# A change to a kernel

A Trainium2 kernel in Tile for eight cores. Each change is traced through the code before it is run; then its result is given, and at the end why.

## The inputs

From the reference program:

~~~python
D_MODEL = 1024
BATCH = 1
SEQ = 256
DEPTH = 2
N_MEM = 256
XA_HEADS = 4
XA_HEAD_DIM = D_MODEL // XA_HEADS
POOL_WINDOWS = (2, 4, 8, 16)
POOL_GROUP_DIM = D_MODEL // 8
POOL_WIDTH = len(POOL_WINDOWS) * POOL_GROUP_DIM
SSM_HEAD_DIM = 64
SSM_INNER = D_MODEL
SSM_HEADS = SSM_INNER // SSM_HEAD_DIM
SSM_GROUPS = 2
SSM_STATE = 128
SSM_CONV = 4
SSM_CHUNK = 128
SSM_GN = SSM_GROUPS * SSM_STATE
SSM_CONV_DIM = SSM_INNER + 2 * SSM_GN
AB_IN = POOL_WIDTH + SSM_INNER + SSM_CONV_DIM + SSM_HEADS
AB_OUT = POOL_WIDTH + SSM_INNER
CONF_DIM = D_MODEL
CONF_KERNEL = 31
SC_DIM = D_MODEL
SC_KERNEL = 3
CD_IN = 2 * CONF_DIM + 3 * SC_DIM
CD_OUT = CONF_DIM + SC_DIM
MLP_HIDDEN = 4 * D_MODEL
N_EVEN = (DEPTH + 1) // 2
N_ODD = DEPTH // 2
RMS_EPS = 1e-6
LN_EPS = 1e-5
kernel_name = 'hybrid_pool_ssd_conformer_shortconv'
~~~

The reference program's inputs, by name, type and shape, before any split over the cores:

~~~text
x: bfloat16 [1, 256, 1024]
mem: bfloat16 [1, 256, 1024]
norm_gains: bfloat16 [2, 6, 1024]
xa_wq: bfloat16 [2, 1024, 1024]
xa_wkv: bfloat16 [2, 1024, 2048]
xa_wo: bfloat16 [2, 1024, 1024]
mlp_w1: bfloat16 [2, 1024, 4096]
mlp_w2: bfloat16 [2, 4096, 1024]
ab_w_in: bfloat16 [1, 1024, 3088]
pool_w: bfloat16 [1, 4, 128, 128]
pool_scale: bfloat16 [1, 512]
ssm_conv_w: bfloat16 [1, 4, 1536]
ssm_conv_b: bfloat16 [1, 1536]
ssm_dt_bias: bfloat16 [1, 16]
ssm_a_log: bfloat16 [1, 16]
ssm_d: bfloat16 [1, 16]
ssm_norm: bfloat16 [1, 1024]
ab_w_out: bfloat16 [1, 1536, 1024]
cd_w_in: bfloat16 [1, 1024, 5120]
conf_dw_w: bfloat16 [1, 31, 1024]
conf_dw_b: bfloat16 [1, 1024]
conf_ln_g: bfloat16 [1, 1024]
conf_ln_b: bfloat16 [1, 1024]
sc_conv_w: bfloat16 [1, 3, 1024]
cd_w_out: bfloat16 [1, 2048, 1024]
~~~

## The kernel

This version passes the check below. Parts that the changes do not touch are left out, as marked.

~~~python
import numpy as np
import ml_dtypes
import concourse.bass as bass
from concourse import mybir
BF = mybir.dt.bfloat16
F32 = mybir.dt.float32
ACT = mybir.ActivationFunctionType
OP = mybir.AluOpType
AX = mybir.AxisListType
ALL = ("core_a", "core_b", "hbm")
PAIR = ("core_a", "core_b")
def input_shard_spec():
# ... lines 13 to 29 left out
def _constants():
# ... lines 31 to 37 left out
    banks = []
# ... lines 39 to 42 left out
def kernel(tc, ins, outs):
    nc = tc.nc
    groups = [list(range(8))]
# ... lines 46 to 48 left out
    half = pid % 2
# ... lines 50 to 53 left out
    V, S, T, G = nc.vector, nc.scalar, nc.tensor, nc.gpsimd
    Q = nc.sync
# ... lines 56 to 58 left out
        tc.tile_pool(name="ps", bufs=6, space=bass.MemoryType.PSUM) as psp,
        tc.tile_pool(name="pf", bufs=2, space=bass.MemoryType.PSUM) as pfp,
        tc.manual_schedule(),
    ):
        def st(shape, dt, name, tag=None):
            return sb.tile(shape, dt, name=name, tag=tag) if tag else sb.tile(shape, dt, name=name)
        def tmp(shape, dt, name):
            n = 4 if dt is F32 else 2
            for d in shape[1:]:
                n *= d
            return tmp_pool.tile(shape, dt, name=name, tag=f"tmp{n}", bufs=6 if n <= 512 else (8 if n <= 1024 else 2))
        def bank(dt=F32):
            return psp.tile([128, 512 if dt is F32 else 1024], dt, name="bank", tag="bank")
        def fbank(dt=F32):
            return pfp.tile([128, 512 if dt is F32 else 1024], dt, name="fbank", tag="fbank")
# ... lines 74 to 79 left out
        ident_t = st([128, 128], BF, "ident_t")
        ident = ident_t[:]
# ... lines 82 to 84 left out
        Q.dma_start(out=xt[0][:], in_=ins["x"][0, 0:128, :])
        S.dma_start(out=ident, in_=id_d[:, :])
        S.dma_start(out=gain_rows[:], in_=ins["norm_gains"][:, :, :].rearrange("l g (k p) -> (l g k) p", p=128))
        Q.dma_start(out=xt[1][:], in_=ins["x"][0, 128:256, :])
        S.dma_start(out=prow[0:48, :], in_=ins["ssm_conv_w"][0].rearrange("t (c p) -> (t c) p", p=128))
        S.dma_start(out=prow[48:60, :], in_=ins["ssm_conv_b"][0].rearrange("(c p) -> c p", p=128))
# ... lines 91 to 94 left out
        Q.dma_start(out=w_a[:, :, 0:64], in_=cols(win, pid * 64, 64))
        Q.dma_start(out=w_a[:, :, 64:66], in_=cols(win, pid * 2 + 3072, 2))
        for i, name in enumerate(("ssm_dt_bias", "ssm_a_log", "ssm_d")):
# ... lines 98 to 103 stand in the diff
            Q.dma_start(out=w_ab[i][:], in_=cols(win, starts[i], 128))
        cst = st([128, 8 * 128], BF, "cst")
        Q.dma_start(out=cst[:], in_=cst_d[:, :])
# ... lines 107 to 109 left out
        pool_m = st([128, 512], BF, "pool_m")
        Q.dma_start(out=pool_m[:], in_=pw_d[bass.ds(quad * 128, 128), :])
        pool_w = st([64, 128], BF, "pool_w")
        Q.dma_start(out=pool_w[:], in_=ins["pool_w"][0, 0])
        w_out = ins["ab_w_out"]
        wo_pool = st([128, 1024], BF, "wo_pool")
        Q.dma_start(out=wo_pool[:], in_=w_out[0, bass.ds(quad * 128, 128), :])
        wo_ssm = st([128, 1024], BF, "wo_ssm")
        Q.dma_start(out=wo_ssm[:], in_=w_out[0, bass.ds(pid * 128 + 512, 128), :])
        mem_t = [st([128, 1024], BF, f"mem{i}") for i in range(2)]
        for i in range(2):
# ... lines 121 to 136 stand in the diff
            if after is not None:
                d, a = t[0:1], after[0:1]
                while len(d.shape) > 2:
# ... lines 140 to 143 left out
        def load(t, src, after=None):
            gate(t, after)
            Q.dma_start(out=t[:], in_=src)
        def load_k(l, after=None):
            wk[l] = st([128, 8, 256], BF, f"wk{l}", "wk")
            load(wk[l], kv[l, :, bass.ds(quad * 256, 256)].rearrange("(k p) c -> p k c", p=128), after)
        def load_q(l, after=None):
            wq[l] = st([128, 8, 256], BF, f"wq{l}", "wq")
            load(wq[l], ins["xa_wq"][l].rearrange("(k p) c -> p k c", p=128), after)
        def load_v(l, after=None):
            wv[l] = st([128, 8, 256], BF, f"wv{l}", "wv")
            load(wv[l], kv[l, :, bass.ds(quad * 256 + 1024, 256)].rearrange("(k p) c -> p k c", p=128), after)
        def load_o(l, after=None):
            wo[l] = st([128, 2, 1024], BF, f"wo{l}", "wo")
            load(wo[l], ins["xa_wo"][l].rearrange("(k p) c -> p k c", p=128), after)
        def load_w1(l, after=None):
            w1[l] = st([128, 8, 512], BF, f"w1_{l}", "w1")
            load(w1[l], ins["mlp_w1"][l].rearrange("(k p) c -> p k c", p=128), after)
        def load_w2(l, i, after=None):
            w2[l, i] = st([128, 2, 1024], BF, f"w2_{l}{i}", f"w2_{i}")
            load(w2[l, i], ins["mlp_w2"][l, 256 * i : 256 * i + 256].rearrange("(k p) c -> p k c", p=128), after)
        def load_cd(i, after=None):
            w_cd[i] = st([128, 8, 128], BF, f"w_cd{i}")
            load(w_cd[i], cols(ins["cd_w_in"], pid * 128 + 1024 * i, 128), after)
        wo_cd = st([128, 2, 1024], BF, "wo_cd")
        def load_cdo(after=None):
            gate(wo_cd, after)
# ... lines 171 to 192 stand in the diff
                sem_no[0] += 1
# ... lines 194 to 200 stand in the diff
            def scatter(dst, src):
                if len(src.shape) == 4:
                    send(dst, src, rearrange="R P S C F -> S P R C F")
                else:
                    send(dst, src, rearrange="R P S F -> S P R F")
            def evac(e, out, in_):
                if e == "A":
                    S.copy(out, in_)
                else:
                    V.tensor_copy(out, in_)
            ones = st([128, 512], BF, "ones")
# ... lines 212 to 215 left out
            eps6, eps5 = eps[:, 0:1], eps[:, 1:2]
# ... lines 217 to 219 left out
            u_pool = st([128, 2, 64], BF, "u_pool")
            xdt = st([128, 640], BF, "xdt")
            G.memset(xdt[:], 0.0)
            vp = st([128, 286], BF, "vp")
# ... lines 224 to 233 left out
            def warm(n):
                for _ in range(n):
                    ps = fbank()
                    T.matmul(ps[:], ones[:, 0:128], ones[:], start=True, stop=True)
            def rsqrt(out, in_, scale, e):
                S.activation(out, in_, ACT.Ln, bias=e, scale=scale)
                S.activation(out, out, ACT.Exp, scale=-0.5)
            hT = st([128, 8, 256], BF, "hT")
            junk = [tmp([128, 1024], BF, f"junk{i}") for i in range(2)]
# ... lines 243 to 246 left out
            warm(8)
            pg = fbank(BF)
            T.transpose(pg[:, 0:96], gain_rows[:], ident_t[0:96, 0:96])
            gains = st([128, 96], F32, "gains")
# ... lines 251 to 256 stand in the diff
                i = (l * 6 + g) * 8
                return gains[:, i : i + 8]
            def gb(ap, n):
                return ap.unsqueeze(2).to_broadcast([128, ap.shape[1], n])
            V.tensor_copy(pall[:], pp[:, 0:62])
            pcol = st([128, 3, 5], F32, "pcol")
            pv = pall[:, 0:60].rearrange("p (t c) -> p c t", c=12)
            for i, c in enumerate((pid, grp + 8, grp + 10)):
# ... lines 265 to 270 stand in the diff
                G.tensor_tensor(
                    dgc[:, 4 * i : 4 * i + 4, :], ident.unsqueeze(1).to_broadcast([128, 4, 128]),
                    gb(pcol[:, i, 0:4], 128), OP.mult,
                )
            dcol = st([128, 1], F32, "dcol")
            for h in range(2):
                r = slice(64 * h, 64 * h + 64)
                G.tensor_copy(dcol[r, :], heads_b[r, 2, h : h + 1])
            dgd = st([128, 128], BF, "dgd")
            G.tensor_scalar(dgd[:], ident, dcol[:], None, OP.mult)
            pairs = [((0, 1), (0, 2)), ((0, 3), (0, 4)), ((0, 5), (1, 0)), ((1, 1), (1, 2)), ((1, 3), (1, 4))]
# ... lines 282 to 300 stand in the diff
            def project(ps, w):
                for k in range(8):
                    T.matmul(ps, w[:, k, :], hT[:, k, :], start=k == 0, stop=k == 7)
# ... lines 304 to 312 left out
            S.activation(e[:], e[:], ACT.Exp, scale=-1.0)
            S.activation(e[:], e[:], ACT.Ln, bias=1.0)
# ... lines 315 to 321 stand in the diff
            V.tensor_copy(dAb[:], dA[:].rearrange("p i h -> p (i h)").unsqueeze(2).to_broadcast([128, 4, 128]))
            xbc = [tmp([128, 256], BF, f"xbc{i}") for i in range(3)]
            def silu(out, ps, bh, name):
# ... lines 325 to 336 left out
            def conv(i):
                ps = bank()
                for k in range(4):
                    T.matmul(ps[:, 0:256], dgc[:, 4 * i + k, :], ups[i][:, k : k + 256], start=k == 0, stop=k == 3)
                silu(xbc[i][:], ps[:, 0:256], phb[:, i : i + 1], f"c{i}")
            in_proj(0, "V")
            in_proj(1, "V")
            cs_ps = bank()
            T.matmul(cs_ps[:, 0:2], tri3[:, 0:128], dA[:, 0, :], start=True, stop=True)
            T.matmul(cs_ps[:, 2:4], ones[:, 0:128], dA[:, 0, :], start=True, stop=False)
# ... lines 347 to 354 stand in the diff
                T.matmul(ps[:, 0:384], dAb[:, h, :], tri3, start=True, stop=False)
                T.matmul(ps[:, 128:384], dAb[:, 2 + h, :], tri2, start=False, stop=False)
                T.matmul(ps[:, 0:384], ident, neg3, start=False, stop=True)
# ... lines 358 to 364 stand in the diff
            for i in range(2):
                V.tensor_tensor(
                    xdt[:, 256 * i : 256 * i + 384].rearrange("p (h c) -> p h c", h=2)[:, :, 0:64],
# ... lines 368 to 413 stand in the diff
                T.matmul(y_ps[:, 128:256], xdt[:, 256 + 128 * h : 384 + 128 * h], M[h][:, 256:384], start=False, stop=False)
            T.matmul(y_ps[:, 0:256], dgd[:], xsT[:], start=False, stop=True)
# ... lines 416 to 439 stand in the diff
                    parts[nm] = st([128, 2, 256], BF, f"{nm}T{l}", f"{nm}T")
                ps = fbank()
# ... lines 442 to 444 left out
            def u_B(l, i, n, e):
                if i == 0 and n == 0:
                    Bt[l] = st([128, 2, 1024], BF, f"B{l}", "Bt")
                ps = fbank()
                for j in range(2):
                    T.matmul(ps[:], parts["v"][:, j, 128 * i : 128 * i + 128], wo[l][:, j, 512 * n : 512 * n + 512], start=j == 0, stop=j == 1)
                evac(e, Bt[l][:, i, 512 * n : 512 * n + 512], ps[:])
            def units(l):
                u = []
                for nm in "kv":
# ... lines 455 to 470 stand in the diff
            for k in range(8):
# ... lines 472 to 538 stand in the diff
                out = ag[b][1]
                if send_r:
                    rsqrt(r_src[:], ps[:, 0:32], 1.0 / 1024, eps6)
                    gather(r_dst, r_src)
                else:
                    v2 = tmp([128, 32], F32, "v2")
                    V.tensor_scalar(v2[:], ps[:, 0:32], 1.0 / 1024, 1e-6, OP.mult, OP.add)
# ... lines 546 to 601 stand in the diff
                s_ps = bank()
# ... lines 603 to 605 left out
                V.tensor_copy(rh[:], r_dst[:, :, bass.ds(half * 16, 16)])
                rc_ps = bank()
                T.matmul(rc_ps[:, 0:2], rh[:].rearrange("p r t -> p (r t)"), pm[:], start=True, stop=True)
# ... lines 609 to 629 stand in the diff
                        for c in range(2):
                            for i in range(2):
                                d = 128 * (4 * p + 2 * c2 + c)
# ... lines 633 to 635 left out
            def part_at(p):
# ... lines 637 to 643 left out
                return ps[:, 0:128].rearrange("p (c t) -> p c t", c=4)
# ... lines 645 to 662 stand in the diff
                    V.tensor_tensor(hid[:, f, :], r[:], r[:], OP.mult)
                src, dst = rs[b]
                def w(f):
                    return w2[l, f // 2][:, f % 2, :]
                acc = [bank() for _ in range(4)]
                for c in range(4):
                    for f in range(3):
                        T.matmul(acc[c][:, 0:256], w(f)[:, 128 * c : 128 * c + 128], hid[:, f, :], start=f == 0, stop=False)
                for c in range(4):
# ... lines 672 to 706 stand in the diff
            S.activation(tg[:], tg[:], ACT.Tanh, scale=0.5)
# ... lines 708 to 718 left out
            vb = tmp([128, 256], BF, "vb")
            vsq = tmp([128, 256], BF, "vsq")
            stat = fbank()
# ... lines 722 to 731 stand in the diff
                        T.matmul(ps_s[:, 0:256], dg3[:, k, :], cp[:, k : k + 256], start=k == 0, stop=k == 2)
# ... lines 733 to 738 left out
# ... lines 739 to 752 stand in the diff
            V.tensor_tensor(var[:], lt[:, 0:2], lt[:, 0:2], OP.mult)
            V.tensor_tensor(var[:], lt[:, 2:4], var[:], OP.subtract)
            V.tensor_scalar(var[:], var[:], 0.0, None, OP.max)
# ... lines 756 to 765 stand in the diff
            T.matmul(lb[:, 0:256], grow[:], dst4[:, 2:4, :].rearrange("p i t -> p (i t)"), start=False, stop=True)
            zh = tmp([128, 256], F32, "zh")
            V.tensor_tensor(zh[:], lr[:, 0:256], vbg[:], OP.mult)
            V.tensor_tensor(zh[:], zh[:], lb[:, 0:256], OP.add)
            tl = tmp([128, 256], F32, "tl")
# ... lines 771 to 777 stand in the diff
                    for c in range(2):
                        d = 128 * (4 * p + 2 * c2 + c)
                        T.matmul(ps[:, 256 * c : 256 * c + 256], wo_cd[:, 0, d : d + 128], cfo[:], start=False, stop=True, skip_group_check=True)
# ... lines 781 to 800 stand in the diff
~~~

## The check

Each version is built for the chip and then run in the instruction-level simulator with its race detector on. The run must end, and the outputs must be finite and agree with the reference within bounds. A version can fail by a data race, a semaphore race, a deadlock, NaN or inf, wrong values, a read of memory that it has not written, or a refusal by the build. The simulator fills memory that was never written with NaN and refuses most reads of bytes that still belong to an earlier tile. Tile gives a tile its slot at its first write; tiles of one tag take their slots in the order in which the code first writes them, while other ready work may be reordered; a deadlock over slots is found when the kernel is built. The race detector takes semaphore waits and drains, with what follows from them, as order. Queue order serves between TensorE's matmuls and transposes, except in the row-tile case below; on another engine it does not order a compute instruction's write after an earlier compute instruction's read, whatever the distance. It also counts as data races, when nothing orders them, two engines on one PSUM bank and 32-partition quadrant, reads included; two matmuls from different row tiles of one tiling mode into one bank and quadrant; and two Pool instructions in which different Q7 cores both read or both write the same 16 partitions, the cores being counted from each operand's start partition. A wait on an engine's compute instruction covers its earlier compute instructions. Most reads of SBUF or PSUM bytes last written under another tensor's name are refused, padding included.

## Change 1, to the kernel above

~~~diff
--- before.py
+++ after.py
@@ -98,6 +98,9 @@
             G.dma_start(out=heads_b[:, i, :], in_=ins[name][0:1, :].partition_broadcast(128))
         G.dma_start(out=prow[60:61, :], in_=ins["ssm_norm"][:, :])
         G.dma_start(out=prow[61:62, :], in_=ins["pool_scale"][:, :])
+        prow2 = st([34, 128], BF, "prow2")
+        G.dma_start(out=prow2[0:31, :], in_=ins["conf_dw_w"][0])
+        G.dma_start(out=prow2[31:34, :], in_=ins["sc_conv_w"][0])
         w_ab = [st([128, 8, 128], BF, f"w_ab{i}") for i in range(4)]
         starts = (pid * 128 + 1536, grp * 128 + 2560, grp * 128 + 2816, pid * 128 + 512)
         for i in range(2):
@@ -121,16 +124,15 @@
             Q.dma_start(out=mem_t[i][:], in_=ins["mem"][0, 128 * i : 128 * i + 128, :])
         xs_own = st([32, 1024], BF, "xs_own")
         Q.dma_start(out=xs_own[:], in_=ins["x"][0, bass.ds(pid * 32, 32), :])
-        prow2 = st([34, 128], BF, "prow2")
-        Q.dma_start(out=prow2[0:31, :], in_=ins["conf_dw_w"][0])
-        Q.dma_start(out=prow2[31:34, :], in_=ins["sc_conv_w"][0])
-        lnp = st([128, 3], BF, "lnp")
-        for i, name in enumerate(("conf_dw_b", "conf_ln_g", "conf_ln_b")):
+        lnp = st([128, 2], BF, "lnp")
+        for i, name in enumerate(("conf_ln_g", "conf_ln_b")):
             Q.dma_start(out=lnp[:, i : i + 1], in_=ins[name][0:1, :].rearrange("o p -> p o"))
         grow = st([128, 128], BF, "grow")
         Q.dma_start(out=grow[:], in_=ins["conf_ln_g"][0:1, :].partition_broadcast(128))
         brow = st([1, 128], BF, "brow")
         Q.dma_start(out=brow[:], in_=ins["conf_ln_b"][0:1, :])
+        dwb = st([1, 128], BF, "dwb")
+        Q.dma_start(out=dwb[:], in_=ins["conf_dw_b"][0:1, :])
         kv = ins["xa_wkv"]
         wk, wq, wv, wo, w1, w2, w_cd = {}, {}, {}, {}, {}, {}, {}
         def gate(t, after):
@@ -171,22 +173,27 @@
             for i in range(2):
                 Q.dma_start(out=wo_cd[:, i, :], in_=ins["cd_w_out"][0, bass.ds(pid * 128 + 1024 * i, 128), :])
         load_k(0)
-        load_v(0)
         def bufs(shape, name):
             return [st(shape, BF, f"{name}{p}") for p in range(2)]
-        rs = [(bufs([128, 8, 4, 32], f"rs{b}_src"), bufs([128, 8, 4, 32], f"rs{b}_dst")) for b in range(2)]
+        halves, thirds, lead = [(0, 4), (4, 8)], [(0, 4), (4, 6), (6, 8)], [(0, 2), (2, 8)]
+        def pieces(cut, shape, name):
+            return [st([shape[0], *shape[1:-2], b - a, shape[-1]], BF, f"{name}{a}") for a, b in cut]
+        rs_cut = [thirds, halves]
+        rs = [
+            (pieces(rs_cut[b], [128, 8, 0, 32], f"rs{b}_src"), pieces(rs_cut[b], [128, 8, 0, 32], f"rs{b}_dst"))
+            for b in range(2)
+        ]
         at_src, at_dst = bufs([128, 8, 4, 16], "at_src"), bufs([128, 8, 4, 16], "at_dst")
-        ag = [(bufs([128, 4, 32], f"h{b}_src"), bufs([128, 8, 4, 32], f"h{b}_dst")) for b in range(2)]
+        ag = [(pieces(lead, [128, 0, 32], f"h{b}_src"), pieces(lead, [128, 8, 0, 32], f"h{b}_dst")) for b in range(2)]
         ss_src = st([128, 8, 32], BF, "ss_src")
         ss_dst = st([128, 8, 32], BF, "ss_dst")
         ln_src = st([128, 4], F32, "ln_src")
         ln_dst = st([128, 8, 4], F32, "ln_dst")
         r_src = st([128, 32], F32, "r_src")
         r_dst = st([128, 8, 32], F32, "r_dst")
-        fin_src = st([128, 8, 32], BF, "fin_src")
-        fin_dst = st([128, 8, 8, 32], BF, "fin_dst")
-        received = [*rs[0][1], *rs[1][1], *at_dst, *ag[0][1], *ag[1][1], ss_dst, ln_dst, fin_dst, r_dst]
-        with tc.collective(replica_groups=groups, shared_outs=[r[:] for r in received], sems=32) as cc:
+        fin_src, fin_dst = bufs([64, 256], "fin_src"), bufs([64, 8, 256], "fin_dst")
+        received = [*rs[0][1], *rs[1][1], *at_dst, *ag[0][1], *ag[1][1], ss_dst, ln_dst, *fin_dst, r_dst]
+        with tc.collective(replica_groups=groups, shared_outs=[r[:] for r in received], sems=36) as cc:
             sem_no = [0]
             def send(dst, src, **kw):
                 sem = cc.sems[sem_no[0]]
@@ -194,7 +201,7 @@
                 inc = cc.remote_dma_broadcast_einops(dst[:], src[:], remote_sem=sem, **kw)
                 cc.wait_inc(sem, inc, acquire=[dst[:]])
             def gather(dst, src):
-                if len(src.shape) == 3:
+                if len(dst.shape) == 4:
                     send(dst, src, repeat="R P C F -> S P R C F")
                 else:
                     send(dst, src, repeat="R P F -> S P R F")
@@ -251,6 +258,8 @@
             pp = fbank(BF)
             T.transpose(pp[:, 0:62], prow[:], ident_t[0:62, 0:62])
             pall = st([128, 62], F32, "pall")
+            p2 = bank(BF)
+            T.transpose(p2[:, 0:34], prow2[:], ident_t[0:34, 0:34])
             V.tensor_scalar(junk[0][:], xt[0][:], ssq[0][:], None, OP.mult)
             V.tensor_copy(gains[:], pg[:, 0:96])
             def gain(l, g):
@@ -265,6 +274,7 @@
                 V.tensor_copy(pcol[:, i : i + 1, :], pv[:, bass.ds(c, 1), :])
             phb = st([128, 3], F32, "phb")
             V.tensor_scalar(phb[:].unsqueeze(2), pcol[:, :, 4:5], 0.5, None, OP.mult)
+            pc2 = st([128, 34], F32, "pc2")
             V.tensor_scalar(junk[1][:], xt[1][:], ssq[1][:], None, OP.mult)
             dgc = st([128, 12, 128], BF, "dgc")
             for i in range(3):
@@ -282,19 +292,28 @@
             gprod = st([128, 40], F32, "gprod")
             for i, (a, b) in enumerate(pairs):
                 G.tensor_tensor(gprod[:, 8 * i : 8 * i + 8], gain(*a), gain(*b), OP.mult)
+            dg31 = st([128, 31, 128], BF, "dg31")
+            dg3 = st([128, 3, 128], BF, "dg3")
+            def dg_part(i):
+                if i == 0:
+                    G.tensor_tensor(dg3[:], ident.unsqueeze(1).to_broadcast([128, 3, 128]), gb(pc2[:, 31:34], 128), OP.mult)
+                a, b = 8 * i, min(8 * i + 8, 31)
+                G.tensor_tensor(dg31[:, a:b, :], ident.unsqueeze(1).to_broadcast([128, b - a, 128]), gb(pc2[:, a:b], 128), OP.mult)
+            dg_part(0)
             G.tensor_scalar(wo_ssm[:], wo_ssm[:], pall[:, 60:61], None, OP.mult)
+            dg_part(1)
             a_pos = st([128, 2], F32, "a_pos")
             for i in range(2):
-                pb = bank(BF)
+                pb, pe = bank(BF), bank(BF)
                 for k in range(8):
-                    T.transpose(pb[:, 128 * k : 128 * k + 128], junk[i][:, 128 * k : 128 * k + 128], ident)
+                    T.transpose((pb if k < 5 else pe)[:, 128 * k : 128 * k + 128], junk[i][:, 128 * k : 128 * k + 128], ident)
                 V.tensor_tensor(
                     hT[:, 0:5, 128 * i : 128 * i + 128],
                     pb[:, 0:640].rearrange("p (k t) -> p k t", k=5),
                     gb(gain(0, 0)[:, 0:5], 128), OP.mult,
                 )
                 for k in range(5, 8):
-                    S.mul(hT[:, k, 128 * i : 128 * i + 128], pb[:, 128 * k : 128 * k + 128], gain(0, 0)[:, k : k + 1])
+                    S.mul(hT[:, k, 128 * i : 128 * i + 128], pe[:, 128 * k : 128 * k + 128], gain(0, 0)[:, k : k + 1])
                 if i == 0:
                     warm(2)
             S.activation(a_pos[:], heads_b[:, 1, :], ACT.Exp)
@@ -315,7 +334,9 @@
             tanh_table()
             for i in range(2):
                 V.tensor_copy(u_pool[:, i, :], pa[i][:, 0:64])
+            V.tensor_copy(pc2[:], p2[:, 0:34])
             V.scalar_tensor_tensor(dtf, dtf, 0.0, e[:], OP.max, OP.add)
+            V.tensor_scalar(pc2[:, 0:31], pc2[:, 0:31], 0.5, None, OP.mult)
             dA = st([128, 2, 2], BF, "dA")
             V.scalar_tensor_tensor(dA[:], dt[:], -1.0, a_pos[:].unsqueeze(1).to_broadcast([128, 2, 2]), OP.mult, OP.mult)
             dAb = st([128, 4, 128], BF, "dAb")
@@ -347,8 +368,6 @@
             T.matmul(cs_ps[:, 2:4], tri3[:, 0:128], dA[:, 1, :], start=False, stop=True)
             ncs = st([128, 4], F32, "ncs")
             V.tensor_scalar(ncs[:], cs_ps[:, 0:4], -1.0, None, OP.mult)
-            conv(0)
-            conv(1)
             E = [tmp([128, 384], BF, f"E{h}") for h in range(2)]
             for h in range(2):
                 ps = bank()
@@ -358,7 +377,17 @@
                 S.activation(E[h][:, 0:256], ps[:, 0:256], ACT.Exp, bias=ncs[:, h : h + 1])
                 S.activation(E[h][:, 256:384], ps[:, 256:384], ACT.Exp, bias=ncs[:, 2 + h : 3 + h])
             xsT, bT, cT = xbc
+            conv(0)
             in_proj(2, "V")
+            conv(1)
+            ps = fbank()
+            T.matmul(ps[0:64, 0:256], u_pool[:, 0, :], pool_m[:, 0:256], start=True, stop=False)
+            T.matmul(ps[0:64, 0:256], u_pool[:, 1, :], pool_m[:, 256:512], start=False, stop=True)
+            pooled = tmp([64, 256], BF, "pooled")
+            V.tensor_copy(pooled[:], ps[0:64, 0:256])
+            conv(2)
+            z_ps = bank()
+            project(z_ps[:, 0:256], w_ab[3])
             pb = bank(BF)
             for i in range(2):
                 T.transpose(pb[:, 128 * i : 128 * i + 128], xsT[:, 128 * i : 128 * i + 128], ident)
@@ -368,46 +397,36 @@
                     pb[:, 128 * i : 128 * i + 128].rearrange("p (h c) -> p h c", h=2),
                     gb(dt[:, i, :], 64), OP.mult,
                 )
-            conv(2)
-            z_ps = bank()
-            project(z_ps[:, 0:256], w_ab[3])
-            zg = tmp([128, 256], F32, "zg")
-            silu(zg[:], z_ps[:, 0:256], None, "z")
-            ps = bank()
-            T.matmul(ps[0:64, 0:256], u_pool[:, 0, :], pool_m[:, 0:256], start=True, stop=False)
-            T.matmul(ps[0:64, 0:256], u_pool[:, 1, :], pool_m[:, 256:512], start=False, stop=True)
-            pooled = tmp([64, 256], BF, "pooled")
-            V.tensor_copy(pooled[:], ps[0:64, 0:256])
+            ps = fbank()
+            T.matmul(ps[:, 0:256], pool_w[:], pooled[:], start=True, stop=True)
+            pool_o = tmp([128, 256], BF, "pool_o")
+            V.tensor_scalar(pool_o[:], ps[:, 0:256], pall[:, 61:62], None, OP.mult)
             g_ps = bank()
             T.matmul(g_ps[:, 0:256], bT[:, 0:128], cT[:], start=True, stop=True)
             T.matmul(g_ps[:, 256:384], bT[:, 128:256], cT[:, 128:256], start=True, stop=True)
-            ps = bank()
-            T.matmul(ps[:, 0:256], pool_w[:], pooled[:], start=True, stop=True)
-            pool_o = tmp([128, 256], BF, "pool_o")
-            S.mul(pool_o[:], ps[:, 0:256], pall[:, 61:62])
+            zg = tmp([128, 256], F32, "zg")
+            silu(zg[:], z_ps[:, 0:256], None, "z")
             log_table()
             M = []
             for h in range(2):
                 m = tmp([128, 384], BF, f"M{h}")
                 V.tensor_tensor(m[:], g_ps[:, 0:384], E[h][:], OP.mult)
                 M.append(m)
-            def out_proj(src, parts, p, engines="AV"):
-                for c2 in range(2):
+            def out_proj(buf, i, parts, engines="AV", rounds=None):
+                a, b = rs_cut[buf][i]
+                src, dst = rs[buf][0][i], rs[buf][1][i]
+                for c in range(a, b):
                     ps = bank()
-                    for c in range(2):
-                        for j, (w, mv) in enumerate(parts):
-                            d = (4 * p + 2 * c2 + c) * 128
-                            T.matmul(
-                                ps[:, 256 * c : 256 * c + 256], w[:, d : d + 128], mv,
-                                start=j == 0, stop=j == len(parts) - 1,
-                            )
-                    evac(
-                        engines[c2],
-                        src[:, :, 2 * c2 : 2 * c2 + 2, :],
-                        ps[:].rearrange("p (c s t) -> p s c t", c=2, s=8),
-                    )
-            out_proj(rs[0][0][0], [(wo_pool, pool_o[:])], 0, "AA")
-            scatter(rs[0][1][0], rs[0][0][0])
+                    for j, (w, mv) in enumerate(parts):
+                        T.matmul(ps[:, 0:256], w[:, 128 * c : 128 * c + 128], mv, start=j == 0, stop=j == len(parts) - 1)
+                    evac(engines[c % len(engines)], src[:, :, c - a, :], ps[:, 0:256].rearrange("p (s t) -> p s t", s=8))
+                scatter(dst, src)
+            memT = st([128, 8, 256], BF, "memT")
+            def u_mem(i, e):
+                pb = fbank(BF)
+                for k in range(8):
+                    T.transpose(pb[:, 128 * k : 128 * k + 128], mem_t[i][:, 128 * k : 128 * k + 128], ident)
+                evac(e, memT[:, :, 128 * i : 128 * i + 128], pb[:].rearrange("p (k t) -> p k t", k=8))
             y_ps = bank()
             for h in range(2):
                 T.matmul(y_ps[:, 0:256], xdt[:, 128 * h : 128 * h + 128], M[h][:, 0:256], start=h == 0, stop=False)
@@ -416,24 +435,21 @@
             yg = tmp([128, 256], BF, "yg")
             V.tensor_tensor(yg[:], y_ps[:, 0:256], zg[:], OP.mult)
             ysq = tmp([128, 256], BF, "ysq")
+            out_proj(0, 0, [(wo_pool, pool_o[:])], "A")
             S.activation(ysq[:], yg[:], ACT.Square)
-            out_proj(rs[0][0][1], [(wo_pool, pool_o[:])], 1, "AA")
-            scatter(rs[0][1][1], rs[0][0][1])
             ss_ps = fbank()
             T.matmul(ss_ps[:, 0:256], ones[:, 0:128], ysq[:], start=True, stop=True)
             V.tensor_copy(ss_src[:], ss_ps[:, 0:256].rearrange("p (s t) -> p s t", s=8))
             scatter(ss_dst, ss_src)
-            for p in range(2):
-                out_proj(rs[1][0][p], [(wo_ssm, yg[:])], p)
-                scatter(rs[1][1][p], rs[1][0][p])
-            memT = st([128, 8, 256], BF, "memT")
+            out_proj(1, 0, [(wo_ssm, yg[:])])
+            out_proj(1, 1, [(wo_ssm, yg[:])])
+            out_proj(0, 1, [(wo_pool, pool_o[:])])
+            out_proj(0, 2, [(wo_pool, pool_o[:])])
+            u_mem(0, "A")
+            u_mem(1, "V")
+            dg_part(2)
             Bt = {}
             parts = {}
-            def u_mem(i, e):
-                pb = fbank(BF)
-                for k in range(8):
-                    T.transpose(pb[:, 128 * k : 128 * k + 128], mem_t[i][:, 128 * k : 128 * k + 128], ident)
-                evac(e, memT[:, :, 128 * i : 128 * i + 128], pb[:].rearrange("p (k t) -> p k t", k=8))
             def u_kv(l, nm, j, e):
                 w = wk[l] if nm == "k" else wv[l]
                 if j == 0:
@@ -455,16 +471,15 @@
                     for j in range(2):
                         u.append(lambda e, nm=nm, j=j: u_kv(l, nm, j, e))
                 for i in range(4):
-                    u.append(lambda e, i=i: u_B(l, i // 2, i % 2, e))
+                    u.append(lambda e, i=i: u_B(l, i % 2, i // 2, e))
                 return u
-            queue = [lambda e, i=i: u_mem(i, e) for i in range(2)] + units(0)
+            queue = units(0)
             def fill(engines):
                 for e in engines:
                     if e == "w":
                         warm(1)
                     else:
                         queue.pop(0)(e)
-            fill("AV")
             x = st([128, 8, 32], F32, "x")
             x2 = st([128, 8, 32], F32, "x2")
             pb = bank(BF)
@@ -472,67 +487,52 @@
                 T.transpose(pb[:, 32 * k : 32 * k + 32], xs_own[:, 128 * k : 128 * k + 128], ident_t[0:32, 0:32])
             V.tensor_copy(x[:].rearrange("p k t -> p (k t)"), pb[:, 0:256])
             V.tensor_tensor(x2[:], x[:], gb(gain(0, 2), 32), OP.mult)
-            p2 = fbank(BF)
-            T.transpose(p2[:, 0:34], prow2[:], ident_t[0:34, 0:34])
-            pc2 = st([128, 34], F32, "pc2")
-            cdc = st([128, 3], F32, "cdc")
-            dg31 = st([128, 31, 128], BF, "dg31")
-            dg3 = st([128, 3, 128], BF, "dg3")
-            def dg_part(i):
-                if i == 0:
-                    G.tensor_scalar(grow[:], grow[:], 0.5, None, OP.mult)
-                    G.tensor_scalar(brow[:], brow[:], 0.5, None, OP.mult)
-                    G.tensor_tensor(dg3[:], ident.unsqueeze(1).to_broadcast([128, 3, 128]), gb(pc2[:, 31:34], 128), OP.mult)
-                a, b = 8 * i, min(8 * i + 8, 31)
-                G.tensor_tensor(dg31[:, a:b, :], ident.unsqueeze(1).to_broadcast([128, b - a, 128]), gb(pc2[:, a:b], 128), OP.mult)
             def bc(r, n):
                 return r.unsqueeze(1).to_broadcast([128, n, 32])
             def fold(ps, dst, n=8):
                 for r in range(n):
                     T.matmul(ps, ident, dst[:, r, :, :], start=r == 0, stop=r == n - 1)
-            def chunks(p):
-                return slice(4 * p, 4 * p + 4)
-            def norm_stage(part, stage, b, row=None, pre=(0, 0), post=(), send_r=True, x2_next=None):
+            def norm_stage(part, cut, stage, b, row=None, pre=(0, 0, 0), post=(), send_r=True, x2_next=None):
                 last = stage == 5
                 g = pairs[stage][0] if not last else (1, 5)
+                gg = gain(*g) if last else gprod[:, 8 * stage : 8 * stage + 8]
                 sq = tmp([128, 8, 32], BF, "sq")
                 mG = tmp([128, 8, 32], F32, "mG")
-                ps = bank()
+                ps = fbank()
                 if row is not None:
                     T.matmul(ps[:, 0:32], ones32[:], row, start=True, stop=False)
                 ms = []
-                for p in range(2):
-                    m = part(p)
+                for i, (lo, hi) in enumerate(cut):
+                    m = part(i)
                     ms.append(m)
-                    warm(pre[p])
-                for p in range(2):
-                    c = chunks(p)
-                    S.activation(sq[:, c], ms[p], ACT.Square)
-                    gg = gain(*g) if last else gprod[:, 8 * stage : 8 * stage + 8]
-                    V.tensor_tensor(mG[:, c], ms[p], gb(gg[:, c], 32), OP.mult)
-                    for k in range(4 * p, 4 * p + 4):
-                        T.matmul(ps[:, 0:32], ones[:, 0:128], sq[:, k, :], start=row is None and k == 0, stop=k == 7)
+                    S.activation(sq[:, lo:hi], m, ACT.Square)
+                    V.tensor_tensor(mG[:, lo:hi], m, gb(gg[:, lo:hi], 32), OP.mult)
+                    if pre[i]:
+                        warm1(pre[i])
+                for k in range(8):
+                    T.matmul(ps[:, 0:32], ones[:, 0:128], sq[:, k, :], start=row is None and k == 0, stop=k == 7)
                 r1 = tmp([128, 32], F32, "r1")
                 rsqrt(r1[:], ps[:, 0:32], 1.0 / 1024, eps6 if row is None else 0.0)
-                for p in range(2):
-                    V.tensor_tensor(mG[:, chunks(p)], mG[:, chunks(p)], bc(r1[:], 4), OP.mult)
                 if last:
                     xo = tmp([128, 8, 32], BF, "xo")
-                    for p in range(2):
-                        V.tensor_tensor(xo[:, chunks(p)], x[:, chunks(p)], mG[:, chunks(p)], OP.add)
+                    for lo, hi in halves:
+                        V.tensor_tensor(mG[:, lo:hi], mG[:, lo:hi], bc(r1[:], hi - lo), OP.mult)
+                    for lo, hi in halves:
+                        V.tensor_tensor(xo[:, lo:hi], x[:, lo:hi], mG[:, lo:hi], OP.add)
                     return xo
-                for p in range(2):
-                    V.tensor_tensor(ag[b][0][p][:], mG[:, chunks(p)], x2[:, chunks(p)], OP.add)
-                    gather(ag[b][1][p], ag[b][0][p])
+                for i, (lo, hi) in enumerate(lead):
+                    V.tensor_tensor(mG[:, lo:hi], mG[:, lo:hi], bc(r1[:], hi - lo), OP.mult)
+                    V.tensor_tensor(ag[b][0][i][:], mG[:, lo:hi], x2[:, lo:hi], OP.add)
+                    gather(ag[b][1][i], ag[b][0][i])
                 mg = tmp([128, 8, 32], F32, "mg")
-                for p in range(2):
-                    V.tensor_tensor(mg[:, chunks(p)], ms[p], gb(gain(*g)[:, chunks(p)], 32), OP.mult)
+                for m, (lo, hi) in zip(ms, cut):
+                    V.tensor_tensor(mg[:, lo:hi], m, gb(gain(*g)[:, lo:hi], 32), OP.mult)
+                if post:
+                    fill(post[0])
                 V.tensor_tensor(mg[:], mg[:], bc(r1[:], 8), OP.mult)
                 V.tensor_tensor(x[:], x[:], mg[:], OP.add)
                 sx = tmp([128, 8, 32], BF, "sx")
                 S.activation(sx[:], x[:], ACT.Square)
-                for f in post[:1]:
-                    fill(f)
                 ps = bank()
                 for k in range(8):
                     T.matmul(ps[:, 0:32], ones[:, 0:128], sx[:, k, :], start=k == 0, stop=k == 7)
@@ -546,56 +546,62 @@
                     e8 = tmp([128, 32], F32, "e8")
                     V.scalar_tensor_tensor(e8[:], v2[:], 8e-6, v2[:], OP.mult, OP.mult)
                     out = (*out, e8[:])
-                V.tensor_tensor(x2[:], x[:], gb(gain(*x2_next), 32), OP.mult) if x2_next else None
                 for f in post[1:]:
                     fill(f)
+                if x2_next:
+                    V.tensor_tensor(x2[:], x[:], gb(gain(*x2_next), 32), OP.mult)
                 return out
+            def warm1(n):
+                for _ in range(n):
+                    ps = bank()
+                    T.matmul(ps[:], ones[:, 0:128], ones[:], start=True, stop=True)
+            def at(h, k):
+                return h[0][:, :, k, :] if k < 2 else h[1][:, :, k - 2, :]
             fill("A")
             m0p = tmp([128, 8, 32], F32, "m0p")
-            for p in range(2):
+            for i, (lo, hi) in enumerate(thirds):
                 ps = bank()
-                fold(ps[:, 0:128], rs[0][1][p])
-                V.tensor_copy(m0p[:, chunks(p), :], ps[:, 0:128].rearrange("p (c t) -> p c t", c=4))
-            ps = bank()
-            for g in range(2):
-                for r in range(4):
-                    T.matmul(ps[:, 32 * g : 32 * g + 32], ident, ss_dst[:, 4 * g + r, :], start=r == 0, stop=r == 3)
-            rg = tmp([128, 2, 32], F32, "rg")
-            rsqrt(rg[:].rearrange("p g t -> p (g t)"), ps[:, 0:64], 1.0 / 512, eps6)
+                fold(ps[:, 0 : 32 * (hi - lo)], rs[0][1][i])
+                V.tensor_copy(m0p[:, lo:hi, :], ps[:, 0 : 32 * (hi - lo)].rearrange("p (c t) -> p c t", t=32))
+                if i == 0:
+                    ps = bank()
+                    for g in range(2):
+                        for r in range(4):
+                            T.matmul(ps[:, 32 * g : 32 * g + 32], ident, ss_dst[:, 4 * g + r, :], start=r == 0, stop=r == 3)
+                    rg = tmp([128, 2, 32], F32, "rg")
+                    rsqrt(rg[:].rearrange("p g t -> p (g t)"), ps[:, 0:64], 1.0 / 512, eps6)
+                    g0 = [bank() for _ in range(2)]
+                    t0 = [tmp([128, 2, 4, 32], F32, f"t0{p}") for p in range(2)]
+                    for p in range(2):
+                        for g in range(2):
+                            fold(g0[p][:, 128 * g : 128 * g + 128], rs[1][1][p][:, 4 * g : 4 * g + 4], 4)
+                        V.tensor_tensor(
+                            t0[p][:], g0[p][:, 0:256].rearrange("p (g c t) -> p g c t", g=2, c=4),
+                            rg[:].unsqueeze(2).to_broadcast([128, 2, 4, 32]), OP.mult,
+                        )
             m0 = tmp([128, 8, 32], F32, "m0")
-            g0 = [bank() for _ in range(2)]
-            t0 = [tmp([128, 2, 4, 32], F32, f"t0{p}") for p in range(2)]
-            for p in range(2):
-                for g in range(2):
-                    fold(g0[p][:, 128 * g : 128 * g + 128], rs[1][1][p][:, 4 * g : 4 * g + 4], 4)
-                V.tensor_tensor(
-                    t0[p][:], g0[p][:, 0:256].rearrange("p (g c t) -> p g c t", g=2, c=4),
-                    rg[:].unsqueeze(2).to_broadcast([128, 2, 4, 32]), OP.mult,
-                )
-            for p in range(2):
-                V.tensor_tensor(m0[:, chunks(p)], t0[p][:, 0], m0p[:, chunks(p), :], OP.add)
-            for p in range(2):
-                V.tensor_tensor(m0[:, chunks(p)], m0[:, chunks(p)], t0[p][:, 1], OP.add)
+            for i, (lo, hi) in enumerate(halves):
+                V.tensor_tensor(m0[:, lo:hi], t0[i][:, 0], t0[i][:, 1], OP.add)
+            for i, (lo, hi) in enumerate(halves):
+                V.tensor_tensor(m0[:, lo:hi], m0[:, lo:hi], m0p[:, lo:hi, :], OP.add)
             load_q(0, rs[1][1][1])
-            load_o(0)
-            h = norm_stage(lambda p: m0[:, chunks(p)], 0, 0, pre=(0, 3), post=("AV", "A"), x2_next=(0, 4))
-            V.tensor_copy(pc2[:], p2[:, 0:34])
-            V.tensor_scalar(pc2[:, 0:31], pc2[:, 0:31], 0.5, None, OP.mult)
-            V.tensor_copy(cdc[:], lnp[:])
-            V.tensor_scalar(cdc[:, 1:3], cdc[:, 1:3], 0.5, None, OP.mult)
-            load_w1(0, h[1])
-            load_w2(0, 0)
+            load_v(0)
+            h = norm_stage(lambda i: m0[:, 4 * i : 4 * i + 4], halves, 0, 0, pre=(0, 2, 0), post=("A", "AA"), x2_next=(0, 4))
+            cdc = st([128, 2], F32, "cdc")
+            V.tensor_scalar(cdc[:], lnp[:], 0.5, None, OP.mult)
+            load_o(0, h[1])
+            load_w1(0)
             def attention(l, h, mid):
                 kT = parts["k"]
                 q_ps = [bank() for _ in range(2)]
                 qT = tmp([128, 2, 128], BF, "qT")
-                for p in range(2):
+                for i, (lo, hi) in enumerate(lead):
                     for j in range(2):
-                        for k in range(4):
+                        for k in range(lo, hi):
                             T.matmul(
-                                q_ps[j][:, 0:128], wq[l][:, 4 * p + k, 128 * j : 128 * j + 128],
-                                h[p][:, :, k, bass.ds(half * 16, 16)],
-                                start=p + k == 0, stop=p == 1 and k == 3,
+                                q_ps[j][:, 0:128], wq[l][:, k, 128 * j : 128 * j + 128],
+                                h[i][:, :, k - lo, bass.ds(half * 16, 16)],
+                                start=k == 0, stop=k == 7,
                             )
                 for j in range(2):
                     evac("AV"[j], qT[:, j, :], q_ps[j][:, 0:128])
@@ -609,21 +615,21 @@
                 mx = tmp([128, 1], F32, "mx")
                 V.reduce_max(mx[:], s_ps[:, 0:256], axis=AX.X)
                 rc = tmp([128, 2], F32, "rc")
-                V.tensor_copy(rc[:], rc_ps[:, 0:2])
+                S.copy(rc[:], rc_ps[:, 0:2])
                 V.tensor_tensor(mx[:], mx[:], rc[:, 1:2], OP.mult)
                 pr = tmp([128, 256], BF, "pr")
                 sm = tmp([128, 1], F32, "sm")
                 S.activation(pr[:], s_ps[:, 0:256], ACT.Exp, bias=mx[:], scale=rc[:, 0:1], accum_out=sm[:])
                 V.reciprocal(sm[:], sm[:])
                 V.tensor_scalar(pr[:], pr[:], sm[:], None, OP.mult)
-                fill(mid)
-                B = Bt[l]
+                fill(mid[0])
                 pb = bank(BF)
                 pT = tmp([128, 256], BF, "pT")
                 for i in range(2):
                     T.transpose(pb[:, 128 * i : 128 * i + 128], pr[:, 128 * i : 128 * i + 128], ident)
                 V.tensor_copy(pT[:], pb[:, 0:256])
-                warm(1)
+                fill(mid[1])
+                B = Bt[l]
                 for p in range(2):
                     for c2 in range(2):
                         ps = bank()
@@ -645,18 +651,19 @@
             def part_rs(b):
                 def part(p):
                     ps = bank()
-                    fold(ps[:, 0:128], rs[b][1][p])
-                    return ps[:, 0:128].rearrange("p (c t) -> p c t", c=4)
+                    lo, hi = rs_cut[b][p]
+                    fold(ps[:, 0 : 32 * (hi - lo)], rs[b][1][p])
+                    return ps[:, 0 : 32 * (hi - lo)].rearrange("p (c t) -> p c t", t=32)
                 return part
             def mlp(l, h, b):
                 hid = st([128, 4, 256], BF, f"hid{l}", "hid")
                 banks = [bank() for _ in range(4)]
                 for f in range(4):
-                    for k in range(4):
-                        T.matmul(banks[f][:, 0:256], w1[l][:, k, 128 * f : 128 * f + 128], h[0][:, :, k, :], start=k == 0, stop=False)
+                    for k in range(2):
+                        T.matmul(banks[f][:, 0:256], w1[l][:, k, 128 * f : 128 * f + 128], at(h, k), start=k == 0, stop=False)
                 for f in range(4):
-                    for k in range(4):
-                        T.matmul(banks[f][:, 0:256], w1[l][:, 4 + k, 128 * f : 128 * f + 128], h[1][:, :, k, :], start=False, stop=k == 3)
+                    for k in range(2, 8):
+                        T.matmul(banks[f][:, 0:256], w1[l][:, k, 128 * f : 128 * f + 128], at(h, k), start=False, stop=k == 7)
                     ps = banks[f][:, 0:256]
                     r = tmp([128, 256], F32, "relu")
                     S.activation(r[:], ps, ACT.Relu)
@@ -672,35 +679,36 @@
                     T.matmul(acc[c][:, 0:256], w(3)[:, 128 * c : 128 * c + 128], hid[:, 3, :], start=False, stop=True)
                     evac("AV"[c % 2], src[0][:, :, c, :], acc[c][:, 0:256].rearrange("p (s t) -> p s t", s=8))
                 scatter(dst[0], src[0])
-                out_proj(src[1], [(w(f), hid[:, f, :]) for f in range(4)], 1)
-                scatter(dst[1], src[1])
-            attention(0, h, "VAVA")
+                for i in (1, 2):
+                    out_proj(b, i, [(w(f), hid[:, f, :]) for f in range(4)])
+            attention(0, h, ("AA", "AV"))
             queue.extend(units(1))
-            dg_part(0)
-            load_w2(0, 1, at_dst[1])
+            dg_part(3)
+            G.tensor_scalar(grow[:], grow[:], 0.5, None, OP.mult)
+            G.tensor_scalar(brow[:], brow[:], 0.5, None, OP.mult)
+            load_w2(0, 0, at_dst[1])
             load_cd(1)
             warm(5)
-            h = norm_stage(part_at, 1, 1, pre=(0, 2), post=("ww", "wwwww"), send_r=False, x2_next=(1, 0))
-            dg_part(1)
-            for n, i in enumerate((0, 3, 4, 2)):
-                load_cd(i, h[1] if n == 0 else None)
-            dg_part(2)
+            h = norm_stage(part_at, halves, 1, 1, pre=(1, 3, 0), post=("www", "wwwwww"), send_r=False, x2_next=(1, 0))
+            load_w2(0, 1, h[1])
+            for i in (0, 3, 4):
+                load_cd(i)
             mlp(0, h, 0)
-            load_k(1, rs[0][1][1])
-            load_v(1)
+            load_cd(2, rs[0][1][1])
+            load_k(1)
             warm(5)
-            h = norm_stage(part_rs(0), 2, 0, row=h[2], pre=(0, 2), post=("ww", "AV"), x2_next=(1, 2))
-            dg_part(3)
+            h = norm_stage(part_rs(0), thirds, 2, 0, row=h[2], pre=(2, 1, 2), post=("www", "wwww"), x2_next=(1, 2))
             tanh_table()
-            load_q(1, h[1])
+            load_v(1, h[1])
+            load_q(1)
             load_o(1)
             load_cdo()
             load_w1(1)
             bk = {i: bank() for i in (1, 0, 3, 4, 2)}
-            for p in range(2):
+            for lo, hi in lead:
                 for i in (1, 0, 3, 4, 2):
-                    for k in range(4):
-                        T.matmul(bk[i][:, 0:256], w_cd[i][:, 4 * p + k, :], h[p][:, :, k, :], start=p + k == 0, stop=p == 1 and k == 3)
+                    for k in range(lo, hi):
+                        T.matmul(bk[i][:, 0:256], w_cd[i][:, k, :], at(h, k), start=k == 0, stop=k == 7)
             rr = r_dst[:].rearrange("p r t -> p (r t)")
             tg = tmp([128, 256], F32, "tg")
             V.tensor_tensor(tg[:], bk[1][:, 0:256], rr, OP.mult)
@@ -722,10 +730,11 @@
             for i in range(2):
                 cv = bank()
                 sl = slice(128 * i, 128 * i + 128)
+                T.matmul(cv[:, 0:128], dwb[:], ones[0:1, 0:128], start=True, stop=False)
                 for k in range(31):
-                    T.matmul(cv[:, 0:128], dg31[:, k, :], vp[:, 128 * i + k : 128 * i + k + 128], start=k == 0, stop=k == 30)
-                S.activation(vsq[:, sl], cv[:, 0:128], ACT.Square, bias=cdc[:, 0:1])
-                V.tensor_scalar(vb[:, sl], cv[:, 0:128], cdc[:, 0:1], None, OP.add)
+                    T.matmul(cv[:, 0:128], dg31[:, k, :], vp[:, 128 * i + k : 128 * i + k + 128], start=False, stop=k == 30)
+                S.activation(vsq[:, sl], cv[:, 0:128], ACT.Square)
+                V.tensor_copy(vb[:, sl], cv[:, 0:128])
                 if i == 0:
                     ps_s = bank()
                     for k in range(3):
@@ -739,14 +748,12 @@
             V.tensor_copy(ln_src[:], stat[:, 0:4])
             gather(ln_dst, ln_src)
             vbg = tmp([128, 256], F32, "vbg")
-            V.tensor_scalar(vbg[:], vb[:], cdc[:, 1:2], None, OP.mult)
+            V.tensor_scalar(vbg[:], vb[:], cdc[:, 0:1], None, OP.mult)
             src, dst = rs[1]
             acc = [bank() for _ in range(4)]
             for c in range(8):
                 T.matmul(acc[c // 2][:, 256 * (c % 2) : 256 * (c % 2) + 256], wo_cd[:, 1, 128 * c : 128 * c + 128], sco[:], start=c % 2 == 0, stop=False, skip_group_check=True)
-            fill("A")
             load_w2(1, 0, ln_dst)
-            load_w2(1, 1)
             lt = tmp([128, 4], F32, "lt")
             V.tensor_reduce(lt[:], ln_dst[:].rearrange("p r f -> p f r"), axis=AX.X, op=OP.add)
             var = tmp([128, 2], F32, "var")
@@ -756,10 +763,14 @@
             st4 = tmp([128, 4], F32, "st4")
             rsqrt(st4[:, 0:2], var[:], 1.0, eps5)
             tanh_table()
-            V.scalar_tensor_tensor(st4[:, 2:4], lt[:, 0:2], -1.0, st4[:, 0:2], OP.mult, OP.mult)
+            fill("AA")
             dst4 = tmp([128, 4, 128], BF, "dst4")
-            for i in range(4):
+            for i in range(2):
                 V.tensor_scalar(dst4[:, i, :], ident, st4[:, i : i + 1], None, OP.mult)
+            nmu = tmp([128, 2], F32, "nmu")
+            V.tensor_scalar(nmu[:], lt[:, 0:2], -1.0, None, OP.mult)
+            for i in range(2):
+                V.tensor_scalar(dst4[:, 2 + i, :], dst4[:, i, :], nmu[:, i : i + 1], None, OP.mult)
             lr, lb = bank(), bank()
             T.matmul(lr[:, 0:256], ones[:, 0:128], dst4[:, 0:2, :].rearrange("p i t -> p (i t)"), start=True, stop=True)
             T.matmul(lb[:, 0:256], brow[:], ones[0:1, 0:256], start=True, stop=False)
@@ -771,7 +782,7 @@
             S.activation(tl[:], zh[:], ACT.Tanh)
             cfo = tmp([128, 256], BF, "cfo")
             V.scalar_tensor_tensor(cfo[:], tl[:], 1.0, zh[:], OP.add, OP.mult)
-            warm(4)
+            fill("A")
             for p in range(2):
                 for c2 in range(2):
                     ps = acc[2 * p + c2]
@@ -781,20 +792,23 @@
                     evac("AV"[c2], src[p][:, :, 2 * c2 : 2 * c2 + 2, :], ps[:].rearrange("p (c s t) -> p s c t", c=2, s=8))
                 scatter(dst[p], src[p])
             log_table()
-            fill("A")
-            h = norm_stage(part_rs(1), 3, 1, pre=(0, 2), post=("ww", "AVA"), x2_next=(1, 4))
-            attention(1, h, "Vww")
+            fill("Aw")
+            h = norm_stage(part_rs(1), halves, 3, 1, pre=(1, 2, 0), post=("ww", "AV"), x2_next=(1, 4))
+            load_w2(1, 1, h[1])
+            attention(1, h, ("AA", "w"))
             warm(5)
-            h = norm_stage(part_at, 4, 0, pre=(0, 2), post=("ww", "wwwww"), send_r=False)
+            h = norm_stage(part_at, halves, 4, 0, pre=(1, 3, 0), post=("www", "wwwwww"), send_r=False)
             mlp(1, h, 0)
             warm(5)
-            xo = norm_stage(part_rs(0), 5, 0, row=h[2], pre=(0, 2))
-            pb = bank(BF)
-            for q in range(4):
-                for c in range(2):
-                    T.transpose(pb[32 * q : 32 * q + 32, 128 * c : 128 * c + 128], xo[:, 2 * q + c, :], ident)
-            V.tensor_copy(fin_src[:].rearrange("p k t -> p (k t)"), pb[:, 0:256])
-            gather(fin_dst, fin_src)
+            xo = norm_stage(part_rs(0), thirds, 5, 0, row=h[2], pre=(2, 1, 2))
             o = outs[0][0].rearrange("(r t) (q c) -> q t r c", t=32, q=4)
-            for q in range(4):
-                (nc.sync, nc.scalar)[q % 2].dma_start(out=o[q], in_=fin_dst[32 * q : 32 * q + 32].rearrange("p r k t -> p r (k t)"))
+            for i in range(2):
+                pb = bank(BF)
+                for q in range(2):
+                    for c in range(2):
+                        T.transpose(pb[32 * q : 32 * q + 32, 128 * c : 128 * c + 128], xo[:, 4 * i + 2 * q + c, :], ident)
+                evac("VA"[i], fin_src[i][:], pb[0:64, 0:256])
+                gather(fin_dst[i], fin_src[i])
+            for i in range(2):
+                for q in range(2):
+                    (nc.sync, nc.scalar)[q].dma_start(out=o[2 * i + q], in_=fin_dst[i][32 * q : 32 * q + 32])
~~~

### Trace

1. The diff in order.
- `prow2` and its two loads move to the G queue, earlier; `lnp` shrinks to 2 columns; new `dwb` [1,128].
- `load_v(0)` moves; `rs` and `ag` become `pieces` lists cut by `thirds`, `halves`, `lead`; `fin_src`, `fin_dst` become pairs on 64 partitions; `sems` goes from 32 to 36; `gather` tests `dst`.
- `p2` becomes a "bank" tile transposed early; `pc2` is declared early; `dg31`, `dg3`, `dg_part` move up, with `dg_part(0)` and `dg_part(1)` around the `wo_ssm` scaling.
- Transposes of `junk` split over `pb` and `pe`.
- The copy into `pc2` and its 0.5 scaling come after the `u_pool` copies.
- SSM phase reordered; `out_proj` goes one chunk per bank; `u_mem` moves; `units` order and `fill` strings change.
- `norm_stage` takes `cut`, puts its statistic in `fbank`; `warm1` is new; m0 sum reordered; attention indexes by `lead` and mlp through `at`; load order changes.
- Conformer bias becomes a K=1 matmul; `st4[:, 2:4]` is replaced by `nmu`; the tail sends two halves.

2. Shapes of `pieces`. For [128,8,0,32], `shape[1:-2]` is [8], so thirds give [128,8,4,32], [128,8,2,32], [128,8,2,32]. For [128,0,32], `shape[1:-2]` is empty, so lead gives [128,2,32] and [128,6,32]. Names end in 0, 4, 6 or 0, 2 and stay distinct. `gather` on an `ag` destination sees 4 dims, and on `fin_dst[i]` [64,8,256] sees 3, which matches the 2-dim source. Shapes agree.

3. Are 36 semaphores enough? Sends: rs0 3, ss 1, rs1 2 make 6; stage 0 sends 2+1 (9); attention 2 (11); stage 1 2 (13); mlp 3 (16); stage 2 3 (19); ln 1 (20); conformer 2 (22); stage 3 3 (25); attention 2 (27); stage 4 2 (29); mlp 3 (32); fin 2 (34). The old version counts 30 against 32, so four more sends get four more semaphores. 34 fits in 36.

4. `p2`: `T.transpose(p2[:, 0:34], prow2[:], ident_t[0:34, 0:34])`. Rows 0 to 30 and 31 to 33 of `prow2` are loaded above under that name, so all 34 are written. The slot of `p2` stays occupied until `V.tensor_copy(pc2[:], p2[:, 0:34])`. Meanwhile `pb`, `pe` for two trips take four more, making 5 of 6, and these are drained by the V multiplies and `S.mul`. Whether `pa` uses this tag is in left-out lines; with slots coming from a free pool, an early `pb` slot can serve it, so nothing printed shows a cycle.

5. `pc2` is the next new order to follow. Who writes its bytes before the first read?
- Declaration: `pc2 = st([128, 34], F32, "pc2")`, after `phb`. A tile() call writes nothing.
- Following code: `V.tensor_scalar(junk[1][:], ...)`, `dgc` products, `dcol`, `dgd`, `pairs`, `gprod`. None names `pc2`.
- Then `dg_part(0)` is called. With i = 0 it runs `G.tensor_tensor(dg3[:], ..., gb(pc2[:, 31:34], 128), OP.mult)` and then a product with a, b = 0, 8 that reads `pc2[:, 0:8]`.
- `dg_part(1)` reads `pc2[:, 8:16]`.
- Then come `a_pos`, the `pb`/`pe` loop and the projections, and only after `tanh_table()` and the `u_pool` copies: `V.tensor_copy(pc2[:], p2[:, 0:34])`, then `V.tensor_scalar(pc2[:, 0:31], pc2[:, 0:31], 0.5, ...)`.

6. Could a left-out line write `pc2` in between? From the declaration to `dg_part(0)` the text is continuous: the hunk at 265 to 270, the printed lines up to `pairs`, and the hunk from 282. No gap lies between the declaration and the first read. `dg_part` is a plain Python function that issues its instructions when called, not a closure kept for later. Could Tile order the G read behind the later V copy? Dependences come from the access history in trace order, so the later copy is a write after the read, and the V copy waits for G rather than the reverse. The read therefore has no producer: at that point `pc2` has had no first write, hence no slot with data. If it ran, `dg3` and `dg31[:, 0:16, :]` would be built from unwritten bytes. This does not close.

7. Remaining places: queue trips. `units(0)` holds 4 k/v units and 4 B units. Taken: "A" 1, stage 0 "A"+"AA" 3, attention "AA" and "AV" 4, total 8. `units(1)`: "AA", "A", "Aw" take 4, stage 3 "AV" 2, attention "AA" 2, total 8. `B = Bt[l]` comes after the last fill, and `u_B(l, 0, 0)` is the first B unit, so `Bt` exists. `load_v(0)` and `load_o(0, h[1])` stand before the units that use them.

8. PSUM in `norm_stage`: `ps = fbank()` stays live across the parts, while `warm1` uses `bank`, so it takes no second fbank. At stage 2 three part banks live until `mg`, plus one for `warm1`: 4 of 6. The `fill(post[0])` fbank comes after `rsqrt` has read `ps`. The split of `pb` and `pe` keeps V on k 0 to 4 and S on k 5 to 7 in separate banks, in line with the PSUM page of the Trainium skill, which reports that two engines in one bank and quadrant collide even when both read.

9. Operands: `dwb[:]` [1,128] against `ones[0:1, 0:128]` is the same K=1 form as `brow`, and its load writes all of it. `nmu` is written before its use, and `dst4[:, 2 + i, :]` is identity times 1/std times -mean, equal to the old value up to rounding. In mlp, `src[0][:, :, c, :]` with c to 3 fits the first third, and pieces 1 and 2 go through `out_proj`. For the tail, rows 32q to 32q+31 with q = 0, 1 fill all 64 partitions of each `fin_src[i]`.

10. Weighing. The one fault found is certain on every schedule, since program order itself puts the G reads of `pc2` ahead of its only writers. It lies early in the kernel, before the first send. Among the listed failures it is a read of memory never written; the simulator's NaN would be the same fault seen later, and a builder that rejects a tile without a slot is a lesser possibility. The forecast is a failure at the first product in `dg_part(0)`.

Verdict before the run: it reads memory that it has not written, or goes out of bounds (chance of passing: 3 in 100).

### Result

The version read memory that it had not written, or went out of bounds.

~~~text
concourse.bass_interp.WorkerFailure: Worker process crashed during simulation: 1 (exit code 1), 2 (exit code 1), 3 (exit code 1), 4 (exit code 1), 5 (exit code 1), 6 (exit code 1), 7 (exit code 1), 8 (exit code 1)
Worker 1 raised RuntimeError: Attempt to read data for sbuf tensor pc2_279 (id: 85) accessed memory that's uninitialized
(The other workers' errors are in this exception's `raised`, and on stderr.)
~~~

## Trying a fix

Steps 5 and 6 found this fault: `pc2_279` in worker 1's RuntimeError is the tile `pc2`, read on G by `dg_part(0)` before its first write. Its copy from `p2` and the 0.5 scaling must both precede that call, so both move up to the declaration.

~~~diff
--- before.py
+++ after.py
@@ -276,4 +276,6 @@
             V.tensor_scalar(phb[:].unsqueeze(2), pcol[:, :, 4:5], 0.5, None, OP.mult)
             pc2 = st([128, 34], F32, "pc2")
+            V.tensor_copy(pc2[:], p2[:, 0:34])
+            V.tensor_scalar(pc2[:, 0:31], pc2[:, 0:31], 0.5, None, OP.mult)
             V.tensor_scalar(junk[1][:], xt[1][:], ssq[1][:], None, OP.mult)
             dgc = st([128, 12, 128], BF, "dgc")
@@ -335,7 +337,5 @@
             for i in range(2):
                 V.tensor_copy(u_pool[:, i, :], pa[i][:, 0:64])
-            V.tensor_copy(pc2[:], p2[:, 0:34])
             V.scalar_tensor_tensor(dtf, dtf, 0.0, e[:], OP.max, OP.add)
-            V.tensor_scalar(pc2[:, 0:31], pc2[:, 0:31], 0.5, None, OP.mult)
             dA = st([128, 2, 2], BF, "dA")
             V.scalar_tensor_tensor(dA[:], dt[:], -1.0, a_pos[:].unsqueeze(1).to_broadcast([128, 2, 2]), OP.mult, OP.mult)
~~~

The transpose into `p2` stands above the moved copy, so `pc2` is whole and its 31 taps are halved before any G product reads them. No tile is added, and the bank of `p2` frees sooner. V now waits earlier for the `prow2` loads, which wait on nothing of V that is printed. The main risk is a second fault in the large reordering that the early crash hid. Chance of passing: 77 in 100.

The patched version passed the check.

The run confirms that the patch cures the fault and that it hid no second one the check can see; the patched version was not run on a chip. The early `dg_part` calls stay. The patch adds an order: the `prow2` loads and the transpose into `p2` now hold V before it scales `junk[1]`. Moving the `dg_part(0)` and `dg_part(1)` calls below the old place of the two `pc2` writes would also put these reads after the writes, and it would keep the bank of `p2` as long as step 4 describes.

## Why change 1 failed

The rule that decides the case, that a version can fail by a read of memory that it has not written, comes from the check's statement. Before the change the order of the code protected these lines: `dg_part(0)` followed the first `attention`, and the copy into `pc2` stood straight after the stage 0 `norm_stage`. By the code, a chip would be harmed too: `dg3` and `dg31[:, 0:16, :]` would be built from whatever bytes lay there, giving wrong convolution weights.

The trace in hindsight. The forecast of the failure was right, and by the real cause. Step 5 decided it by listing the reads in `dg_part(0)` and `dg_part(1)` ahead of the copy; step 6 closed the gap with the unbroken printed text from the declaration to the first call.

Recounted, these hold: 34 sends against 36 semaphores, 30 before; 8 units taken per layer. The sends of `attention` stand in left-out lines; both totals take two per call, one for each buffer of `at_dst`.

The patched version keeps the 36 semaphores, the fill order, the split banks and the `dwb` matmul, so what steps 3, 7, 8 and 9 accepted stands for the check. Step 4 rested in part on left-out lines about `pa`, and the patched version frees the bank of `p2` earlier.

To carry over. When a change moves calls of a helper earlier, list every tile the helper reads and find, in issue order, the write of those columns before the first call; a tile() line higher up writes nothing.
